# A change to a kernel

A Trainium2 kernel in raw Bass. Each change is traced through the code before it is run; then its result is given, and at the end why.

## The inputs

From the reference program:

~~~python
D_MODEL = 1024
BATCH = 1
SEQ = 1024
DEPTH = 2
DEC_BATCH = 8
DEC_SEQ = 4
PAST_LEN = 2048
PAGE_SIZE = 128
D_MIX = D_MODEL
H_A = 4
W_A = (3 * D_MIX) // 8
DV_A = W_A // H_A
DK_A = DV_A // 2
CHUNK_A = 128
POOL_WINDOWS = (2, 4, 8, 16)
G_B = 4
W_B = D_MIX // 4
CG_B = W_B // G_B
POOL_HIST = 15
DH_C = 64
W_C = D_MIX - W_A - W_B
H_C = W_C // DH_C
Q_BLOCK = 128
D_FF = 4 * D_MODEL
EPS = 1e-6
FGATE_BIAS_C = 3.0
IN_SIZES = (H_A * DK_A, H_A * DK_A, W_A, H_A, H_A, W_A, W_B, W_C, W_C, W_C, H_C)
N_IN = H_A * DK_A * 2 + W_A * 2 + H_A * 2 + W_B + W_C * 3 + H_C
kernel_name = "hymba_mlstm_pool_fox_decode_step"
_drawn_inputs = setup_inputs
def setup_inputs(seed: int = 0) -> dict:
    key = jax.random.key(seed)
    ks = jax.random.split(key, 26)
    f32 = jnp.float32
    def nrm(k, shape, s):
        return jax.random.normal(k, shape, f32) * s
    n_pages = PAST_LEN // PAGE_SIZE
    n_phys = (5 * DEC_BATCH * n_pages + 3) // 4
    page_table = jax.random.permutation(ks[0], n_phys)[:DEC_BATCH * n_pages].reshape(DEC_BATCH, n_pages).astype(jnp.int32)
    off_fa = col_offset(4)
    off_fc = col_offset(10)
    gate_off = jnp.zeros((N_IN,), f32)
    gate_off = gate_off.at[off_fa:off_fa + H_A].set(jnp.linspace(3.0, 6.0, H_A))
    gate_off = gate_off.at[off_fc:off_fc + H_C].set(FGATE_BIAS_C)
    return {
        "x_prompt": nrm(ks[1], (BATCH, SEQ, D_MODEL), 1.0),
        "x_sample": nrm(ks[2], (DEC_BATCH, DEC_SEQ, D_MODEL), 1.0),
        "c_prompt": nrm(ks[3], (BATCH, D_MODEL), 1.0),
        "c_sample": nrm(ks[4], (DEC_BATCH, D_MODEL), 1.0),
        "cache_k": nrm(ks[5], (DEPTH, n_phys, PAGE_SIZE, H_C, DH_C), 1.0),
        "cache_v": nrm(ks[6], (DEPTH, n_phys, PAGE_SIZE, H_C, DH_C), 1.0),
        "cache_logf": jax.nn.log_sigmoid(nrm(ks[7], (DEPTH, n_phys, PAGE_SIZE, H_C), 1.0) + FGATE_BIAS_C),
        "page_table": page_table,
        "state_C": nrm(ks[8], (DEPTH, DEC_BATCH, H_A, DV_A, DK_A), 0.1),
        "state_n": nrm(ks[9], (DEPTH, DEC_BATCH, H_A, DK_A), 0.1),
        "state_m": nrm(ks[10], (DEPTH, DEC_BATCH, H_A), 0.5),
        "state_pool": nrm(ks[11], (DEPTH, DEC_BATCH, POOL_HIST, W_B), 1.0),
        "w_ada": nrm(ks[12], (DEPTH, D_MODEL, 6 * D_MODEL), 0.5 * D_MODEL ** -0.5),
        "b_ada": nrm(ks[13], (DEPTH, 6 * D_MODEL), 0.02),
        "g_norm1": 1.0 + nrm(ks[14], (DEPTH, D_MODEL), 0.05),
        "g_norm2": 1.0 + nrm(ks[15], (DEPTH, D_MODEL), 0.05),
        "w_in": nrm(ks[16], (DEPTH, D_MODEL, N_IN), D_MODEL ** -0.5),
        "b_in": nrm(ks[17], (DEPTH, N_IN), 0.02) + gate_off[None, :],
        "g_head_a": 1.0 + nrm(ks[18], (DEPTH, H_A, DV_A), 0.05),
        "w_pool": nrm(ks[19], (DEPTH, G_B, CG_B, CG_B), CG_B ** -0.5),
        "s_pool": 1.0 + nrm(ks[20], (DEPTH, W_B), 0.1),
        "w_out": nrm(ks[21], (DEPTH, D_MIX, D_MODEL), D_MIX ** -0.5),
        "w_up": nrm(ks[22], (DEPTH, D_MODEL, D_FF), D_MODEL ** -0.5),
        "w_down": nrm(ks[23], (DEPTH, D_FF, D_MODEL), D_FF ** -0.5),
        "g_final": 1.0 + nrm(ks[24], (D_MODEL,), 0.05),
    }
def setup_inputs(seed=0):
    import zlib
    import numpy as np
    out = dict(_drawn_inputs(seed))
    spreads = {}
    factors = {'cache_logf': 4.945, 'g_head_a': 8.0, 's_pool': 3.16}
    for name, (base, spread) in spreads.items():
        noise = np.random.default_rng([zlib.crc32(name.encode()), seed]).standard_normal(out[name].shape)
        drawn = base * np.exp(spread * noise) if base else spread * noise
        out[name] = __import__('jax').numpy.asarray(drawn.astype(out[name].dtype))
    for name, factor in factors.items():
        out[name] = (out[name] * factor).astype(out[name].dtype)
    return out
~~~

## The kernel

This version passes the check below. Parts that the changes do not touch are left out, as marked.

~~~python
import numpy as np
import concourse.bass as bass
from concourse import mybir
from concourse.alu_op_type import AluOpType as ALU
F32, F32R, I32, BF16 = mybir.dt.float32, mybir.dt.float32r, mybir.dt.int32, mybir.dt.bfloat16
ACT = mybir.ActivationFunctionType
AXX = mybir.AxisListType.X
P = 128
LAYERS, DM, DFF = 2, 1024, 4096
SEQ, NB, NT = 1024, 8, 4
NS = NB * NT
TOK = SEQ + NS
NCH, CW = 3, TOK // 3
KT = DM // P
CH = SEQ // P
TT = CH + 1
HA, DK, DV = 4, 48, 96
HC, DH = 6, 64
HIST = 15
PAGES, PG = 16, 128
PAST = PAGES * PG
# ... lines 22 to 24 left out
QA, KA, VA, GT, OA, U, QC, KC, VC, NF = 0, 2, 4, 7, 8, 11, 13, 16, 19, 22
# ... lines 26 to 32 left out
CONST, NCONST = columns([("ident", P), ("tri", P), ("ones", P), ("head", HC * P), ("pair", 2 * P), ("rep", 32),
# ... lines 34 to 38 left out
def trunk(nc, xT, cT, consts, suffix, params, g_final, w_first, first_params, w_ada, next_params, w_in, w_out, w_ff, state, hist, kv, lfT, pages,
# ... lines 40 to 47 left out
    def tile(name, shape, offset, dt=F32):
        made[name] = made.get(name, 0) + 1
        assert made[name] == 1
        return nc.alloc_sbuf_tensor_at(name, shape, dt, offset=offset)
    ROW = TOK * 4
    con = tile("con", [P, NCONST], region(NCONST * 4))
# ... lines 54 to 62 left out
    T0 = region(4 * ROW + 128)
# ... lines 64 to 67 left out
    F = tile("F", [P, NF, TOK], F0)
# ... lines 69 to 84 left out
    PS = nc.alloc_psum_tensor("PS", [P, 8, 512], F32)
# ... lines 86 to 91 left out
    def c(name, rows=P):
        return con[0:rows, CONST[name]]
# ... lines 94 to 105 left out
        def link(ins):
            n[0] += 1
            ins.then_inc(done, 1)
            eng.wait_ge(done, base + n[0])
# ... lines 110 to 160 left out
    def spread_roots(pe, N):
        pe.wait_ge(N["inverted"], 1)
        for half in range(2):
            for g in (half, 2 + half):
                r = slice(32 * g, 32 * g + 32)
                last = nc.tensor.matmul(PS[:, 6 + g // 2, NQ * half:NQ * (half + 1)], con[r, CONST["head"]][:, 0:P], rr[r, 0:NQ],
                                        start=True, stop=True, skip_group_check=True)
            if half == 0:
                last = nc.tensor.matmul(PS[:, 5, 480:512], con[0:32, CONST["head"]][:, 0:P], rr[0:32, NQ:NQ + NS], start=True, stop=True,
                                        skip_group_check=True)
            last.then_inc(N["spread"], 1)
            pe.wait_ge(N["spread"], half + 1)
# ... lines 173 to 176 left out
    def modulate(act, N, sc, sh):
        for k in range(KT):
# ... lines 179 to 182 left out
            nc.scalar.activation(aH[:, k, 0:SEQ], t[:], ACT.Copy).then_inc(N["high"], 1)
    def scale_rows(dve, N, sc, sh):
        link = chain_on(dve, N["chain"])
        def lower_half(k):
            dve.wait_ge(N["high"], k + 1)
            nc.vector.tensor_tensor(aL[:, k, 0:SEQ], plain[k % 4][:], aH[:, k, 0:SEQ].bitcast(F32), ALU.subtract).then_inc(N["low"], 1)
        def sample_columns():
# ... lines 190 to 196 left out
            nc.vector.tensor_tensor(aL[:, :, SEQ:TOK], few[:], aH[:, :, SEQ:TOK].bitcast(F32), ALU.subtract).then_inc(N["few"], 1)
# ... lines 198 to 208 left out
    def stream(name, source, spot=lambda n: n % 2, home=lambda n: (whi[n % 2], wlo[n % 2]), freed=lambda n: NCH * (n - 1) if n >= 2 else 0, landed_before=0):
        loaded = [sem(f"{name}_loaded{i}") for i in range(2)]
        s = {n: sem(f"{name}_{n}") for n in ("high", "split", "done", "room", "used")}
# ... lines 212 to 218 left out
        def split_high(pool, n):
# ... lines 220 to 222 left out
            nc.gpsimd.tensor_copy(home(n)[0][:], raw[spot(n)][:]).then_inc(s["high"], 1)
        def split_low(dve, n):
            wh, wl = home(n)
            dve.wait_ge(s["high"], n + 1)
            nc.vector.tensor_tensor(wl[:], raw[spot(n)][:], wh[:].bitcast(F32), ALU.subtract).then_inc(s["split"], 1)
        return s, load, split_high, split_low
    def part_product(p, part, k, high, low, home=None):
# ... lines 230 to 234 left out
    def panel(pe, s, n, high, low, beside=None, after=None):
# ... lines 236 to 246 left out
    def panel_by_tile(pe, s, n, high, low, tile_ready, beside=None, after=None):
# ... lines 248 to 295 left out
    with nc.Block() as block:
        @block.sync
        def _(sp):
# ... lines 299 to 311 left out
            sp.dma_start(con[:], consts).then_inc(i_con, 16)
# ... lines 313 to 370 left out
        def _(pe):
            def rows(i):
# ... lines 373 to 396 left out
            for i in range(BLOCKS):
                rows(i)
# ... lines 399 to 460 left out
        S = {}
        at = base
        for key, n in (("sums0", 2 * CW), ("sums1", CW), ("square0", 2 * CW), ("square1", 2 * CW), ("roots0", CW // 2), ("roots1", CW // 4)):
# ... lines 464 to 474 left out
    def phase_norm(S, N, first, dest, sc, sh):
# ... lines 476 to 488 left out
        def spread(pe, ph):
            w = WIDE[ph] // 4
            pe.wait_ge(N["inverted"], first + ph + 1)
            for half in range(2):
                for g in (half, 2 + half):
                    r = slice(32 * g, 32 * g + 32)
                    out = PS[:, 3 + g // 2, w * half:w * half + w] if ph == 0 else PS[:, 6 + g // 2, P + w * half:P + w * half + w]
                    last = nc.tensor.matmul(out, con[r, CONST["head"]][:, 0:P], S[f"roots{ph}"][r, :], start=True, stop=True, skip_group_check=True)
                last.then_inc(N["spread"], 1)
                pe.wait_ge(N["spread"], 2 * (first + ph) + half + 1)
# ... lines 499 to 513 left out
        def high(act, ph, k):
            act.wait_ge(N["scaled"], KT * (first + ph) + k + 1)
            nc.scalar.activation(dh[:, k, prompt(ph)], buffer(ph, k)[:, 0:tokens(ph)], ACT.Identity, bias=mod[:, sh + k, 0:1]).then_inc(N["high"], 1)
        def low(dve, ph, k):
            dve.wait_ge(N["high"], KT * (first + ph) + k + 1)
            r = prompt(ph)
            nc.vector.scalar_tensor_tensor(dl[:, k, r], buffer(ph, k)[:, 0:tokens(ph)], mod[:, sh + k, 0:1], dh[:, k, r].bitcast(F32),
                                           ALU.add, ALU.subtract).then_inc(N["low"], 1)
        def samples(dve, link):
# ... lines 523 to 530 left out
            nc.vector.tensor_tensor(dl[:, :, SEQ:TOK], few_[:], dh[:, :, SEQ:TOK].bitcast(F32), ALU.subtract).then_inc(N["few"], 1)
# ... lines 532 to 540 left out
        return sums, spread, root, invert, scale, high, low, finish
    ORDER = PANEL_ROWS
    NPAN = len(ORDER)
    START = 9
    UNITS = [(ch, P) for ch in range(CH)] + [(CH, NS)]
    row_at = lambda r: F0 + r * ROW
    vC = tile("vC", [P, TT, HC * DH], aH0 + 13984)
# ... lines 548 to 553 stand in the diff
    w2, w4, w8 = [tile(f"window{i}", [P, TOK], row_at(18 + i)) for i in range(3)]
    ext = tile("ext", [P, 2, NB, HIST + NT], row_at(21))
    e2 = [tile(f"e{i}", [P, NB, HIST + NT], row_at(21) + 1216 + 640 * i) for i in range(4)]
    tail = tile("tail", [P, 2, HIST], row_at(21) + 1216 + 4 * 640)
    unit0 = row_at(VC)
    qz = tile("qz", [P, 2, 2, P], unit0)
    qs = [tile(f"qs{i}", [P, 2, P], unit0 + 2048 + 1024 * i) for i in range(2)]
    vA = [tile(f"vA{i}", [P, HA, DV + 1], unit0 + 4096 + 1568 * i) for i in range(2)] + [tile("vAs", [P, HA, DV + 1], T0 + 3 * ROW + 2048)]
    num = [tile(f"num{i}", [P, HA, DV + 1], unit0 + 7232 + 1568 * i) for i in range(2)] + [tile("nums", [P, HA, DV + 1], T0 + 2 * ROW + 1792)]
    wK = [tile("wK", [P, 2 * P], unit0 + 10368), tile("wKs", [P, 2 * P], T0 + 2 * ROW + 512)]
# ... lines 564 to 569 left out
    heads = [tile("heads", [P, HA, DV], kept0 + 2208), tile("headss", [P, HA, DV], T0 + 3 * ROW)]
    assert 2208 + 1536 <= 4096
    C0 = tile("C0", [P, 2 * NB, DV + 1], F0)
    wKb = tile("wKb", [P, NB, 2 * P], row_at(KA))
    qB = tile("qB", [P, HA, NB * (NS + NT)], T0 + ROW)
    qss = tile("qss", [P, 2, NS], T0 + 2 * ROW + 1536)
    def projection(l):
# ... lines 577 to 587 left out
        S = {n: sem(f"unit_{n}") for n in names}
# ... lines 589 to 593 left out
        Z = F[:, GT, :]
        ada_loaded = [sem(f"ada_loaded{i}") for i in range(3)]
        ada_rows, ada_taken, ada_folded, ada_moved, ada_clean = (sem(f"ada_{n}") for n in ("rows", "taken", "folded", "moved", "clean"))
# ... lines 597 to 610 left out
        with nc.Block() as block:
            @block.sync
            def _(sp):
# ... lines 614 to 616 left out
                with nc.allow_non_contiguous_dma(reason="rows of 15"):
# ... lines 618 to 648 left out
                sp.dma_start(o_k[bass.ds(l, 1)].rearrange("a p b n -> (a p) b n"), F[:, KC:KC + 3, :]).then_inc(late_store, 16)
# ... lines 650 to 655 left out
                sp.dma_start(o_v[bass.ds(l, 1)].rearrange("a p b n -> (a p) b n"), F[:, VC:VC + 3, :]).then_inc(row_store, 16)
                sp.wait_ge(late_store, 64)
            @block.gpsimd
            def _(pool):
# ... lines 660 to 665 left out
                if begun:
                    pool.sem_inc(s["high"], 2)
# ... lines 668 to 674 left out
                pool.wait_ge(s["high"], 3)
                pool.wait_ge(s["room"], NCH)
                nc.gpsimd.tensor_copy(F[32:32 + HA, GT, :], F[96:96 + HA, QA, :]).then_inc(gated, 1)
                pool.wait_ge(gated, 1)
                nc.gpsimd.tensor_copy(F[0:HA, GT, :], F[32:32 + HA, QA, :]).then_inc(gated, 1)
                pool.wait_ge(gated, 2)
                pool.wait_ge(s["room"], 2 * NCH)
                nc.gpsimd.tensor_copy(F[64:64 + HC, GT, :], F[32:32 + HC, QA + 1, :]).then_inc(gated, 1)
# ... lines 683 to 706 left out
            def _(pe):
# ... lines 708 to 751 left out
                        last = nc.tensor.matmul(PS[0:n, 4, h * P:h * P + n], con[0:HA, CONST["head"]][:, h * P:h * P + n],
                                                Mrow[0:HA, t0:t0 + n], start=True, stop=True)
# ... lines 754 to 862 left out
                nc.tensor.matmul(PS[:, 6, 0:3 * P], ident, con[:, CONST["head"]][:, 0:3 * P], start=True, stop=True).then_inc(ada_clean, 1)
# ... lines 864 to 889 left out
            def _(act):
                def emptied(n, part):
                    r = ORDER[n]
                    act.wait_ge(s["done"], NCH * n + part + 1)
                    nc.scalar.activation(F[:, r, part * CW:(part + 1) * CW], PS[:, part, 0:CW], ACT.Sigmoid if OA <= r < OA + 3 else ACT.Identity,
                                         scale=con[:, CONST["scale"].start + r:CONST["scale"].start + r + 1],
                                         bias=par[:, PARAM["b_in"].start + r:PARAM["b_in"].start + r + 1]).then_inc(s["room"], 1)
                def emptied_first(n):
                    r = ORDER[n]
                    act.wait_ge(s["done"], 5 + n)
                    nc.scalar.activation(three(F[:, r, :]), banks(n), ACT.Identity, scale=con[:, CONST["scale"].start + r:CONST["scale"].start + r + 1],
                                         bias=par[:, PARAM["b_in"].start + r:PARAM["b_in"].start + r + 1]).then_inc(s["room"], NCH)
                def pool_moved(j):
                    act.wait_ge(pooled, j + 1)
                    nc.scalar.activation(three(F[:, U + j, :]), PS[:, 3:6, 0:CW], ACT.Identity, scale=par[:, PARAM["pool"]][:, j:j + 1]).then_inc(mixed_pool, 1)
                def query(u):
# ... lines 906 to 910 left out
                    for e in range(2):
                        r = slice(64 * e, 64 * e + 64)
                        last = nc.scalar.activation(qz[r, :, e, 0:n], F[r, QA:QA + 2, ch * P:ch * P + n], ACT.Copy)
# ... lines 914 to 1009 left out
            def _(dve):
                link = chain_on(dve, chain)
                def log_forget():
                    dve.wait_ge(logs_done, 3)
                    link(nc.vector.tensor_scalar(lf[:], Z, 0.0, None, ALU.min))
                    link(nc.vector.tensor_tensor(lf[:], lf[:], logs[:], ALU.subtract))
# ... lines 1016 to 1024 left out
                    link(nc.vector.tensor_tensor(R3[0:HA, :], F[0:HA, GT, :], Brow[0:HA, :], ALU.subtract))
                def maxima():
                    g = R3[0:HA, :]
                    dve.wait_ge(rows_done, 1)
                    link(nc.vector.tensor_tensor_scan(F[0:HC, GT, 0:SEQ], Mrow[0:HC, 0:SEQ], LC[0:HC, 0:SEQ], 0.0, ALU.mult, ALU.add))
                    link(nc.vector.tensor_tensor_scan(Mrow[0:HA, 0:SEQ], g[:, 0:SEQ], g[:, 0:SEQ], 0.0, ALU.max, ALU.max))
                    m0 = par[0:HA, PARAM["m0"]]
                    for t in range(NT):
# ... lines 1033 to 1038 stand in the diff
                    link(nc.vector.tensor_tensor(w[:, 0:SEQ].rearrange("p (b t) -> p b t", b=CH), pro(R3), end(pro(Mrow), CH, P), ALU.subtract))
                    nc.vector.tensor_tensor(w[:, SEQ:TOK].rearrange("p (b t) -> p b t", b=NB), sam(R3), end(sam(Mrow), NB, NT),
                                            ALU.subtract).then_inc(rows_done, 1)
                    link(nc.vector.tensor_scalar(arow[0:HA, 0:P], Mrow[0:HA, 0:P], -1.0, None, ALU.mult))
                    link(nc.vector.tensor_tensor(pro(arow)[:, 1:CH], pro(Mrow)[:, 0:CH - 1, P - 1:P].to_broadcast([HA, CH - 1, P]),
                                                 pro(Mrow)[:, 1:CH], ALU.subtract))
                    nc.vector.tensor_tensor(sam(arow), per_token(m0), sam(Mrow), ALU.subtract).then_inc(rows_done, 1)
                def window(dst, src, step, rows, n):
                    link(nc.vector.tensor_copy(dst[rows, 0:step], src[rows, 0:step]))
                    link(nc.vector.tensor_tensor(dst[rows, step:n], src[rows, step:n], src[rows, 0:n - step], ALU.add))
                def window_ext(dst, src, step, first, rows):
                    link(nc.vector.tensor_tensor(dst[rows, :, first:], src[rows, :, first:], src[rows, :, first - step:HIST + NT - step], ALU.add))
                def averages(j):
                    if j == 0:
                        dve.wait_ge(s["room"], 4 * NCH)
                        dve.wait_ge(pool_load, 32)
                        for i in range(2):
                            link(nc.vector.tensor_copy(ext[:, i, :, HIST:], F[:, U + i, SEQ:TOK].rearrange("p (b t) -> p b t", b=NB)))
                        nc.vector.tensor_copy(tail[:], F[:, U:U + 2, SEQ - HIST:SEQ]).then_inc(tails, 1)
                    u, ue = F[:, U + j, :], ext[:, j]
# ... lines 1059 to 1073 left out
                    for rows, w, we in parts:
                        wd = con[rows, CONST["width"]][:, j:j + 1]
                        cnt = con[rows, CONST["count"]][:, 16 * j:16 * j + 16]
                        link(nc.vector.tensor_tensor(w[rows, 0:16], w[rows, 0:16], cnt, ALU.mult))
                        link(nc.vector.scalar_tensor_tensor(ubar[j][rows, 0:SEQ], w[rows, 0:SEQ], wd, u[rows, 0:SEQ], ALU.mult, ALU.subtract))
                        link(nc.vector.scalar_tensor_tensor(ubar[j][rows, SEQ:TOK].rearrange("p (b t) -> p b t", b=NB),
                                                            we[rows, :, HIST:], wd, ue[rows, :, HIST:], ALU.mult, ALU.subtract))
                    dve.sem_inc(averaged, 1)
                def clip(u):
# ... lines 1083 to 1087 left out
                    for h in range(HA):
                        last = nc.vector.tensor_scalar(E[u % 2][0:n, h * P:h * P + n], PS[0:n, 4, h * P:h * P + n],
                                                       cols[0:n, ch, 0, h:h + 1], 0.0, ALU.subtract, ALU.max)
                    last.then_inc(S["clipped"], 1)
                def keys(u):
# ... lines 1093 to 1100 left out
                    if u == CH:
# ... lines 1102 to 1104 left out
                        m_ = con[0:n, CONST["batch"]].rearrange("p (b o) -> p b o", o=1).to_broadcast([n, NB, 2 * P])
                        last = nc.vector.tensor_tensor(wKb[0:n], k_, m_, ALU.mult)
                    last.then_inc(S["keys"], 1)
                def scale_query(u):
# ... lines 1109 to 1111 left out
                    if u < CH:
                        nc.vector.tensor_tensor(qs[u % 2][:], F[:, QA:QA + 2, ch * P:ch * P + n], f_, ALU.mult)
                        nc.vector.tensor_copy(alast[:, :, ch:ch + 1], f_[:, :, n - 1:n]).then_inc(S["scaled"], 1)
                        return
                    link(nc.vector.tensor_tensor(qss[:], F[:, QA:QA + 2, SEQ:TOK], f_[:, :, 0:NS], ALU.mult))
# ... lines 1117 to 1125 left out
                def weigh(u):
# ... lines 1127 to 1130 left out
                    if u == CH:
                        m_ = con[0:n, CONST["block"]].rearrange("p (o t) -> p o t", o=1).to_broadcast([n, HA, NS])
# ... lines 1133 to 1179 left out
                def join(u):
                    ch, n = UNITS[u]
                    dve.wait_ge(S["heads"], u + 1)
                    for j in range(3):
                        last = nc.vector.tensor_scalar(F[:, VA + j, ch * P:ch * P + n], PS[:, 3 if u == CH else 4, j * P:j * P + n],
                                                       par[:, PARAM["head"]][:, j:j + 1], None, ALU.mult)
# ... lines 1186 to 1205 left out
                for n in range(START, NPAN):
# ... lines 1207 to 1230 left out
                    if u == CH + 1:
                        dve.wait_ge(S["joined"], CH)
                        for j in range(3):
                            link(nc.vector.tensor_tensor(F[:, OA + j, 0:SEQ], F[:, OA + j, 0:SEQ], F[:, VA + j, 0:SEQ], ALU.mult))
# ... lines 1235 to 1240 left out
                link(nc.vector.tensor_tensor(F[:, OA:OA + 3, SEQ:TOK], F[:, OA:OA + 3, SEQ:TOK], F[:, VA:VA + 3, SEQ:TOK], ALU.mult))
# ... lines 1242 to 1245 left out
    MIX = (OA, OA + 1, OA + 2, U, U + 1, QC, QC + 1, QC + 2)
    PAIRS, QW = HC // 2, PAST // 4 + NT
    GP = 4
    STEPS = PAGES // GP
    VC0 = F0 + VC * ROW
    Fb = tile("Fb", [P, 2, SEQ], VC0)
# ... lines 1252 to 1258 stand in the diff
    KVp = [tile(f"KVp{i}", [P, 2 * HC * DH], a) for i, a in enumerate(kv0)]
    RING = len(kv0) // GP
    D0 = aH0 + 2 * 3072
    LFb = [tile(f"LFb{i}", [P, QW], D0 + 2080 * i) for i in range(3)]
    picked = tile("picked", [P, HC, DH], D0 + 6240)
    lowest = tile("lowest", [P, 4, 2], D0 + 7776)
# ... lines 1265 to 1270 left out
    T1 = T0 + ROW
    Qb = tile("Qb", [P, NB, 3, 32], T1)
    PTs = [tile(f"PTs{i}", [P, GP, P], T1 + 3072 + 2048 * i) for i in range(2)]
    PN = tile("PN", [P, NB, NS], T1 + 7168)
    PTn = [tile(f"PTn{i}", [NS, P], T1 + 8192 + 512 * i) for i in range(2)]
    OsB = tile("OsB", [P, NB, DH], T1 + 9216)
    Sel = tile("Sel", [P, NB, HC * NT], T1 + 11264)
    cum = tile("cum", [HC, NB, NT], T1 + 12032)
    share = tile("share", [NB, P], T1 + 12160)
# ... lines 1280 to 1285 stand in the diff
    chunks = lambda u: units[u][1] // 4 + 1
    LAST = 3 * NB - 1
    assert LAST + 2 == NU + 1
    slots = []
    def page_number(sp, n):
        return sp.value_load(ptab[0:1, n:n + 1], min_val=0, max_val=kv.shape[1] - 1)
    first_numbers = {}
# ... lines 1293 to 1295 left out
    def slot_table():
        def take(key, owner):
            slots.append((key, owner))
        for i in range(NU + 2):
            if i < NU and i % CH == 0:
                for half in range(2):
                    for e in range(2):
                        take(("forget", i // CH, e, half), "act" if e else "dve")
# ... lines 1304 to 1320 left out
            if i >= LAST:
                take((("stats",), ("weights",), ("picked",))[i - LAST], "dve")
    slot_table()
    index = {key: i for i, (key, _) in enumerate(slots)}
    emptied = [sum(o == owner for _, o in slots[:i + 1]) for i, (_, owner) in enumerate(slots)]
    bank = {key: 4 + i % 4 for i, (key, _) in enumerate(slots)}
    piece = {}
    for u in range(NU):
        for e in range(2):
            for a in range(chunks(u)):
                piece[u, e, a] = len(piece)
# ... lines 1332 to 1338 stand in the diff
        lfl = [sem(f"fox_sums{i}") for i in range(3)]
        kvl = [sem(f"fox_kv{i}") for i in range(RING)]
        hp = lambda e: slice(64 * e, 64 * e + 64)
        def is_full(eng, key):
            eng.wait_ge(S["filled"], index[key] + 1)
        def is_empty(eng, key):
# ... lines 1345 to 1349 left out
        with nc.Block() as block:
            @block.sync
            def _(sp):
                def sums_of(b):
                    rows = past_sums[bass.ds(l, 1), :, b].rearrange("a r (o n) -> (a r) o n", o=1).to_broadcast([32, NT, PAST // 4])
                    sp.dma_start(LFb[b % 3][:, 0:QW - NT], rows).then_inc(lfl[b % 3], 16)
# ... lines 1356 to 1362 left out
                for i in range(STEPS, NB * STEPS):
                    b, step = divmod(i, STEPS)
                    if step == 0 and b >= 3:
                        is_full(sp, ("past turned", b - 3))
# ... lines 1367 to 1369 left out
                    if i >= RING:
                        sp.wait_ge(S["past_mixed"], i - RING + 1)
                    for n in pages_of(i):
                        page_in(sp, l, n, numbers[n])
                is_full(sp, ("turned", NU - 2, 1, chunks(NU - 2) - 1))
                for n in range(2):
# ... lines 1376 to 1381 stand in the diff
                nc.gpsimd.memset(LFn[:], BIG).then_inc(S["zero"], 1)
                nc.gpsimd.memset(PN[:], 0.0).then_inc(S["zero"], 1)
                nc.gpsimd.tensor_copy(cum[:], LC[0:HC, SEQ:TOK].rearrange("p (b t) -> p b t", b=NB)).then_inc(S["cumulated"], 1)
                pool.wait_ge(S["zero"], 3)
                for j in range(3):
                    for e in range(2):
                        r = hp(e)
                        h = 2 * j + e
                        nc.gpsimd.tensor_copy(Qb[r, :, j, h * NT:(h + 1) * NT], F[r, QC + j, SEQ:TOK].rearrange("p (b t) -> p b t", b=NB))\
# ... lines 1391 to 1398 left out
                for i in range(NU):
                    b, part = divmod(i, 3)
                    if i == 0:
                        is_empty(pool, ("new",))
                        fill(0)
                    if part == 0:
                        pool.wait_ge(S["past_exp"], b + 1)
# ... lines 1406 to 1411 stand in the diff
                    nc.gpsimd.tensor_copy(whi[n][:], raw[n][:]).then_inc(out_high, 1)
# ... lines 1413 to 1424 stand in the diff
                        pe.wait_ge(S["low"], 2 * i)
                    n = (qb + 1) * P
                    for half in range(qb // 4 + 1):
                        m = min(512, n - 512 * half)
                        for e in range(2):
                            nc.tensor.matmul(PS[:, 2 * e + half, 0:m], F[hp(e), QC + j, qb * P:(qb + 1) * P],
                                             F[hp(e), KC + j, 512 * half:512 * half + m], start=True, stop=half < qb // 4)
                    if i == 0:
                        pe.wait_ge(S["masks"], 2)
                    for e in range(2):
                        nc.tensor.matmul(PS[:, 2 * e + qb // 4, m - P:m], one_hot[:], future[:], start=False, stop=True).then_inc(S["qk"], 1)
                def turn(u):
                    for e in range(2):
                        pe.wait_ge(S["exp"], 2 * u + e + 1)
                        for a in range(chunks(u)):
                            key = ("turned", u, e, a)
                            has_room(pe, key)
                            for k in range(4 * a, min(4 * a + 4, units[u][1] + 1)):
                                last = nc.tensor.transpose(PS[:, bank[key], (k % 4) * P:(k % 4 + 1) * P], Trow[u % 2][e][:, k * P:(k + 1) * P], ident)
                            last.then_inc(S["filled"], 1)
                def mixed(u):
# ... lines 1446 to 1448 left out
                    if u + 1 < NU:
                        turn_inverse(u + 1, bank[key])
                    if (u + 2) % 3 == 1 and (u + 2) // 3 < NB:
                        new_turned((u + 2) // 3, bank[key])
                    for k in range(qb + 1):
                        for e in range(2):
                            if k % 4 == 0:
                                is_empty(pe, ("turned", u, e, k // 4))
                            last = nc.tensor.matmul(PS[hp(e), bank[key], 0:P], vC[:, k, (2 * j + e) * DH:(2 * j + e + 1) * DH],
                                                    PT[piece[u, e, k // 4] % 6][:, k % 4, :], start=k == 0, stop=k == qb, skip_group_check=True)
                    last.then_inc(S["filled"], 1)
                def new():
# ... lines 1461 to 1464 left out
                    nc.tensor.matmul(PS[96:128, bank[key], 0:NS], con[0:HC, CONST["rep"]], cum[:].rearrange("p b t -> p (b t)"),
                                     start=True, stop=False, skip_group_check=True)
                    for b in range(NB):
                        for j in range(3):
                            last = nc.tensor.matmul(PS[96:128, bank[key], NT * b:NT * b + NT], Qb[:, b, j, :],
                                                    F[:, KC + j, SEQ + NT * b:SEQ + NT * b + NT], start=False, stop=j == 2, skip_group_check=True)
                    last.then_inc(S["filled"], 1)
                def scores(b):
                    key = ("scores", b)
                    has_room(pe, key)
                    for step in range(STEPS):
                        i = b * STEPS + step
                        pe.wait_ge(kvl[i % RING], 16 * GP * (i // RING + 1))
                        for j in range(3):
                            for q in range(GP):
                                last = nc.tensor.matmul(PS[32 * q:32 * q + 32, bank[key], step * PG:(step + 1) * PG], Qb[:, b, j, :],
                                                        KVp[GP * (i % RING) + q][:, j * PG:(j + 1) * PG],
                                                        start=j == 0, stop=j == 2, skip_group_check=True)
                    last.then_inc(S["filled"], 1)
                def past_turned(b):
# ... lines 1485 to 1487 left out
                    for step in range(STEPS):
                        last = nc.tensor.transpose(PS[:, bank[key], step * P:(step + 1) * P], LFb[b % 3][:, step * PG:(step + 1) * PG], ident)
                    last.then_inc(S["filled"], 1)
                    if b == 0:
                        key = ("new turned", b)
                        has_room(pe, key)
                        turn_inverse(0, bank[key])
                        new_turned(b, bank[key]).then_inc(S["filled"], 1)
# ... lines 1496 to 1503 left out
                def past_mixed(b):
# ... lines 1505 to 1507 left out
                    for step in range(STEPS):
                        i = b * STEPS + step
                        for q in range(GP):
                            last = nc.tensor.matmul(PS[32 * q:32 * q + 32, bank[key], 0:HC * DH], PTs[b % 2][:, step, 32 * q:32 * q + 32],
                                                    KVp[GP * (i % RING) + q][:, HC * DH:2 * HC * DH], start=step == 0,
                                                    stop=step == STEPS - 1 and q < GP - 1, skip_group_check=True)
                        last.then_inc(S["past_mixed"], 1)
                    pe.wait_ge(S["new_out"], b + 1)
                    nc.tensor.matmul(PS[96:128, bank[key], 0:HC * DH], PTn[b % 2][:, 96:128], vC[0:NS, CH, :], start=False, stop=True,
                                     skip_group_check=True).then_inc(S["filled"], 1)
                def turn_stats():
# ... lines 1519 to 1521 left out
                    nc.tensor.transpose(PS[0:NB, bank[key], 0:P], low[:, 0:NB], ident)
                    nc.tensor.transpose(PS[0:NB, bank[key], P:2 * P], low[:, NB:2 * NB], ident).then_inc(S["filled"], 1)
                def turn_weights():
                    key = ("weights",)
                    has_room(pe, key)
                    pe.wait_ge(S["weights"], 1)
                    nc.tensor.transpose(PS[:, bank[key], 0:NB], share[:], ident[0:NB, 0:NB]).then_inc(S["filled"], 1)
                def pick():
                    key = ("picked",)
                    has_room(pe, key)
                    pe.wait_ge(S["selected"], NB + 1)
                    for b in range(NB):
                        for e in range(2):
                            sel = Sel[:, b, :].rearrange("p (j e t) -> p e j t", j=3, e=2)[:, e]
                            last = nc.tensor.matmul(PS[hp(e), bank[key], 12 * b:12 * b + 12], OsB[:, b, :], sel,
                                                    start=True, stop=True, skip_group_check=True)
                    last.then_inc(S["filled"], 1)
                for i in range(NU + 2):
                    if i < NU:
                        if i % CH == 0:
                            forget(i // CH)
                        query_key(i)
                    b, part = divmod(i, 3)
                    if b < NB and part == 2:
                        past_mixed(b)
# ... lines 1547 to 1562 left out
            def turned_copy(eng, copy, name, u):
                for e in range(2):
                    for a in range(chunks(u)):
                        key = ("turned", u, e, a)
                        if slots[index[key]][1] == name:
                            is_full(eng, key)
                            at_ = piece[u, e, a]
                            if at_ >= 6:
                                is_full(eng, ("mixed", piece_user[at_ - 6]))
                            m = min(4, units[u][1] + 1 - 4 * a)
                            copy(PT[at_ % 6][:, 0:m, :], PS[:, bank[key], 0:m * P].rearrange("p (k n) -> p k n", k=m)).then_inc(S[name], 1)
            @block.vector
            def _(dve):
                link = chain_on(dve, S["chain"])
                def forget(j):
                    for half in range(2):
# ... lines 1579 to 1584 left out
                        nc.vector.tensor_copy(Fb[:, 0, half * 512:(half + 1) * 512], PS[:, bank[key], :]).then_inc(S["dve"], 1)
# ... lines 1586 to 1624 left out
                def mixed(u):
# ... lines 1626 to 1633 left out
                    nc.vector.tensor_tensor(F[:, QC + j, qb * P:(qb + 1) * P], PS[:, bank[key], 0:P], norms[u % 2][:], ALU.mult).then_inc(S["dve"], 1)
                def past_mixed(b):
                    key = ("past mixed", b)
                    is_full(dve, key)
                    if b:
                        dve.wait_ge(S["selected"], b)
# ... lines 1640 to 1643 left out
                    nc.vector.tensor_reduce(OsB[:, b, :], picked[:].rearrange("p h d -> p d h"), axis=AXX, op=ALU.add).then_inc(S["selected"], 1)
                def gather_stats():
                    key = ("stats",)
                    is_full(dve, key)
                    nc.vector.tensor_copy(both[:], PS[0:NB, bank[key], 0:2 * P].rearrange("p (a n) -> p a n", a=2)).then_inc(S["dve"], 1)
                    is_empty(dve, key)
                    link(nc.vector.tensor_reduce(top[:], both[:, 0, :].rearrange("p (q r) -> p r q", q=4), axis=AXX, op=ALU.min))
                    nc.vector.tensor_tensor(four(share[:]), wide_top, four(both[:, 0, :]), ALU.subtract).then_inc(S["gap"], 1)
                    dve.wait_ge(S["share"], 1)
# ... lines 1653 to 1655 left out
                    nc.vector.tensor_tensor(four(share[:]), four(share[:]), wide_top, ALU.mult).then_inc(S["weights"], 1)
                def pick_weights():
# ... lines 1658 to 1661 left out
                    nc.vector.tensor_tensor(Sel[:], k_, w_, ALU.mult).then_inc(S["selected"], 1)
                    dve.wait_ge(S["selected"], NB + 1)
# ... lines 1664 to 1671 left out
                for i in range(NU + 2):
# ... lines 1673 to 1681 left out
                    if i == 1:
                        is_full(dve, ("new turned", 0))
                        new_turned(0, bank["new turned", 0])
                        take_inverse(0, bank["new turned", 0]).then_inc(S["dve"], 1)
# ... lines 1686 to 1698 left out
                    if i == LAST + 2:
                        is_full(dve, ("mixed", max(u for at_, u in enumerate(piece_user) if at_ % 6 < 2)))
                        dve.wait_ge(out_high, 1)
                        nc.vector.tensor_tensor(wlo[0][:], raw[0][:], whi[0][:].bitcast(F32), ALU.subtract).then_inc(out_split, 1)
                        picked_out()
            @block.scalar
            def _(act):
                copy = lambda out, in_: nc.scalar.activation(out, in_, ACT.Copy)
                def forget(j):
                    for half in range(2):
# ... lines 1709 to 1714 left out
                        copy(Fb[:, 1, half * 512:(half + 1) * 512], PS[:, bank[key], :]).then_inc(S["act"], 1)
# ... lines 1716 to 1725 left out
                def past_turned(b):
# ... lines 1727 to 1730 left out
                    copy(PTs[b % 2][:], PS[:, bank[key], :].rearrange("p (k n) -> p k n", k=GP)).then_inc(S["act"], 1)
                for i in range(NU + 2):
# ... lines 1733 to 1745 left out
                    if i == LAST:
                        act.wait_ge(S["gap"], 1)
                        nc.scalar.activation(share[:], share[:], ACT.Exp).then_inc(S["share"], 1)
    def out_and_mlp(l):
# ... lines 1750 to 1781 left out
        reload, high, late_high, mixed, chain, residual, stored = (sem(f"out_{n}") for n in
# ... lines 1783 to 1788 left out
        ada_rows, ada_taken, ada_folded, ada_moved, ada_clean, nxt_loaded = (sem(f"ada_{n}") for n in ("rows", "taken", "folded", "moved", "clean", "next"))
# ... lines 1790 to 1795 left out
        with nc.Block() as block:
# ... lines 1797 to 1823 left out
            def _(pool):
                def mix_high(part, k):
                    nc.gpsimd.tensor_copy(hH[:, k, cut(part)], F[:, MIX[k], cut(part)]).then_inc(late_high, 1)
# ... lines 1827 to 1926 left out
            def _(act):
# ... lines 1928 to 1969 left out
                for k in range(KT):
                    nc.scalar.activation(hH[:, k, cut(0)], F[:, MIX[k], cut(0)], ACT.Copy).then_inc(high, 1)
# ... lines 1972 to 1991 left out
            def _(dve):
# ... lines 1993 to 2005 left out
                def mix_low(part, k):
                    if part:
                        dve.wait_ge(late_high, KT * (part - 1) + k + 1)
                    else:
                        dve.wait_ge(high, k + 1)
                    nc.vector.tensor_tensor(hL[:, k, cut(part)], F[:, MIX[k], cut(part)], hH[:, k, cut(part)].bitcast(F32), ALU.subtract).then_inc(mixed, 1)
# ... lines 2012 to 2044 left out
                def by_phases(run):
                    _, _, _, invert, scale, _, low, _ = (mid, end)[run]
                    final = run and last_layer
                    rows = final_rows(0)
                    for ph in range(2):
                        for j in range(KT):
# ... lines 2051 to 2056 left out
                            for k in beside:
                                next(rows) if final else scale(dve, 0, k)
# ... lines 2059 to 2081 left out
                for g in range(FF_GROUPS):
                    for j in range(KT):
# ... lines 2084 to 2091 left out
                        nc.vector.tensor_tensor(aL[:, j, :], t, aH[:, j, :].bitcast(F32), ALU.subtract).then_inc(s["used"], 1)
# ... lines 2093 to 2124 left out
def input_columns():
# ... lines 2126 to 2132 left out
    for t, o, n in ((OA, 5, 384), (VA, 2, 384), (U, 6, 256), (QC, 7, 384), (KC, 8, 384), (VC, 9, 384)):
# ... lines 2134 to 2136 left out
    return idx
def constants():
    c = np.zeros((P, NCONST), np.float32)
    p, n = np.arange(P)[:, None], np.arange(P)[None]
    c[:, CONST["ident"]] = p == n
    c[:, CONST["tri"]] = np.where(n > p, BIG, 0)
    c[:, CONST["ones"]] = 1.0 / DM
# ... lines 2144 to 2149 stand in the diff
        c[h, at:at + 64] = 1
    t = np.arange(NS)[None]
    c[:, CONST["block"]] = p // NT == t // NT
    c[:, CONST["later"]] = np.where(np.arange(NT)[None] > p % NT, BIG, 0)
    c[:, CONST["batch"]] = p // NT == np.arange(NB)[None]
    for j in range(2):
        w = np.where(p < 64, (2, 8)[j], (4, 16)[j])
        t = np.arange(16)[None]
        c[:, CONST["count"].start + 16 * j:CONST["count"].start + 16 * j + 16] = w / np.minimum(w, t + 1)
        c[:, CONST["width"].start + j] = 1 / w[:, 0]
    s = np.ones(NF)
    s[KA:KA + 2] = DK ** -0.5
    s[QC:QC + 3] = -DH ** -0.5
    c[:, CONST["scale"]] = s
    c[:, CONST["eps"]] = EPS
    c[:, CONST["fold"]] = p % 32 == np.arange(9)[None]
    c[:, CONST["own"]] = (p % 32) // NT == np.arange(HC)[None]
    c[:, CONST["pick"]] = p % 32 == np.arange(HC * NT)[None]
# ... lines 2168 to 2171 left out
def kernel(**a):
# ... lines 2173 to 2176 left out
    rows = np.concatenate([a["x_prompt"].reshape(SEQ, DM), a["x_sample"].reshape(NS, DM)])
# ... lines 2178 to 2184 left out
    for name, v in (("b_in", b_in), ("b_ada", a["b_ada"]), ("g2", a["g_norm2"]),
                    ("head", a["g_head_a"].reshape(L, -1)), ("pool", a["s_pool"])):
# ... lines 2187 to 2207 left out
    ins = {
        "xT": feature_major(rows), "cT": feature_major(np.concatenate([a["c_prompt"], a["c_sample"]])),
# ... lines 2210 to 2251 left out
~~~

## The check

Each version is built for the chip and then run in the instruction-level simulator with its race detector on. The run must end, and the outputs must be finite and agree with the reference within bounds. A version can fail by a data race, a semaphore race, a deadlock, NaN or inf, wrong values, a read of memory that it has not written, or a refusal by the build. The simulator fills memory that was never written with NaN and refuses most reads of bytes that still belong to an earlier tile.

## Change 1, to the kernel above

~~~diff
--- before.py
+++ after.py
@@ -548,6 +548,8 @@
     small0 = aH0 + 13984 + TT * HC * DH * 4
     R3, Brow, mtrow, logs, lf = [tile(name, [P, TOK], row_at(r)) for r, name in enumerate(("R3", "Brow", "mtrow", "logs", "lf"), QC)]
     LC, Mrow, arow = [tile(name, [P, TOK], T0 + r * ROW) for r, name in enumerate(("LC", "Mrow", "arow"))]
+    forget_parts = tile("forget_parts", [P, TOK], row_at(GT), F32R)
+    forget_high = tile("forget_high", [P, TOK], row_at(QC + 4), F32R)
     E = [tile(f"E{s}", [P, 4 * P], T0 + 3 * ROW + 2048 * s) for s in range(2)]
     mid_rows = tile("mid_rows", [P, 3 * P], T0 + 3 * ROW)
     ubar = [tile(f"ubar{j}", [P, TOK], row_at(16 + j)) for j in range(2)]
@@ -1033,6 +1035,10 @@
                         before = m0 if t == 0 else sam(Mrow)[:, :, t - 1]
                         link(nc.vector.tensor_tensor(sam(Mrow)[:, :, t], before, sam(R3)[:, :, t], ALU.max))
                     link(nc.vector.tensor_tensor(mtrow[0:HA, :], Brow[0:HA, :], Mrow[0:HA, :], ALU.add))
+                    whole, high = F[0:HC, GT, 0:SEQ], forget_high[0:HC, 0:SEQ]
+                    link(nc.vector.tensor_copy(high, whole))
+                    link(nc.vector.tensor_tensor(forget_parts[32:32 + HC, 0:SEQ], whole, high.bitcast(F32), ALU.subtract))
+                    link(nc.vector.tensor_copy(forget_parts[0:HC, 0:SEQ], high.bitcast(F32)))
                     def end(view, n, width):
                         return view[:, :, width - 1:width].to_broadcast([HA, n, width])
                     w = R3[32:32 + HA, :]
@@ -1252,7 +1258,6 @@
     Trow = [[tile(f"Trow{s}{e}", [P, SEQ], W0 + 4096 * (2 * s + e)) for e in range(2)] for s in range(2)]
     PT = [tile(f"PT{i}", [P, 4, P], a) for i, a in enumerate([W0 + 16384 + 2048 * i for i in range(4)] + [VC0 + 8192, VC0 + 10240])]
     assert 8192 + 4096 <= 3 * ROW
-    Frow = F[0:HC, GT, 0:SEQ]
     early = (15, 16, 17, 18, 20)
     kv0 = [small0 + 3072 * i for i in early + tuple(i for i in range(22) if i not in early)] + [aH0 + 3072 * i for i in range(2)]
     assert small0 + 22 * 3072 + 1600 <= F0 + GT * ROW
@@ -1280,6 +1285,7 @@
     LFn = tile("LFn", [P, NB, NT], T0 + 4 * ROW)
     one_hot = tile("one_hot", [P, P], T0, BF16)
     future = tile("future", [P, P], T0 + 256, BF16)
+    row_spread = tile("row_spread", [32 + HC, 2 * P], T0 + 512, F32R)
     norms = [tile(f"norms{i}", [P, P], T0 + 2112 + 512 * i) for i in range(2)]
     units = [(j, qb) for j in range(PAIRS) for qb in (0, 7, 2, 5, 1, 6, 3, 4)]
     NU = len(units)
@@ -1332,7 +1338,7 @@
     piece_user = [u for u, e, a in piece]
     def attention(l):
         names = ("filled", "act", "dve", "qk", "low", "exp", "inverted", "new_out", "chain", "zero", "query", "cumulated", "fill", "min", "past_exp", "pad",
-                 "past_mixed", "gap", "share", "weights", "selected", "masks")
+                 "past_mixed", "gap", "share", "weights", "selected", "masks", "rows")
         S = {n: sem(f"fox_{n}") for n in names}
         values_out = sem("in_rows_out")
         out_loaded, out_high, out_split = [sem(f"ff_loaded{n}") for n in range(2)], sem("ff_high"), sem("ff_split")
@@ -1376,6 +1382,12 @@
                     sp.dma_start(raw[n][:], w_out[l * KT + n]).then_inc(out_loaded[n], 16)
             @block.gpsimd
             def _(pool):
+                def spread_rows(j):
+                    if j:
+                        for e in range(2):
+                            is_full(pool, ("forget", j - 1, e, 1))
+                    nc.gpsimd.tensor_copy(row_spread[:], c("head", 32 + HC)[:, 2 * j * P:(2 * j + 2) * P]).then_inc(S["rows"], 1)
+                spread_rows(0)
                 nc.gpsimd.tensor_copy(one_hot[:], ident).then_inc(S["masks"], 1)
                 nc.gpsimd.tensor_copy(future[:], c("tri")).then_inc(S["masks"], 1)
                 nc.gpsimd.memset(Qb[:], 0.0).then_inc(S["zero"], 1)
@@ -1406,6 +1418,8 @@
                         nc.gpsimd.tensor_copy(PN[:, b, NT * b:NT * b + NT], LFb[b % 3][:, QW - NT:QW]).then_inc(S["pad"], 1)
                     if part == 1 and b + 1 < NB:
                         fill(b + 1)
+                    if i in (2, CH + 2):
+                        spread_rows(i // CH + 1)
                 for n in range(2):
                     pool.wait_ge(out_loaded[n], 16)
                     is_full(pool, ("turned", NU - 1, n, chunks(NU - 1) - 1))
@@ -1413,12 +1427,13 @@
             @block.tensor
             def _(pe):
                 def forget(j):
+                    pe.wait_ge(S["rows"], j + 1)
                     for half in range(2):
                         for e in range(2):
                             key = ("forget", j, e, half)
                             has_room(pe, key)
-                            nc.tensor.matmul(PS[:, bank[key], :], con[0:HC, CONST["head"]][:, (2 * j + e) * P:(2 * j + e + 1) * P],
-                                             F[0:HC, GT, half * 512:(half + 1) * 512], start=True, stop=True).then_inc(S["filled"], 1)
+                            nc.tensor.matmul(PS[:, bank[key], :], row_spread[:, e * P:(e + 1) * P], forget_parts[0:32 + HC, half * 512:(half + 1) * 512],
+                                             start=True, stop=True).then_inc(S["filled"], 1)
                 def query_key(i):
                     j, qb = units[i]
                     if i:
@@ -2144,6 +2159,7 @@
     c[::32, CONST["head"].start:CONST["head"].start + P] = 1
     for h in range(HC):
         c[h, CONST["head"].start + h * P:CONST["head"].start + (h + 1) * P] = 1
+        c[32 + h, CONST["head"].start + h * P:CONST["head"].start + (h + 1) * P] = 1
         c[h, CONST["rep"].start + h * NT:CONST["rep"].start + (h + 1) * NT] = 1
     for h in range(HA):
         at = CONST["pair"].start + (h // 2) * P + 64 * (h % 2)
~~~

### Trace

1. The hunks, in order.
- Two F32R tiles: `forget_parts` at `row_at(GT)` (row 7 of `F`), `forget_high` at `row_at(QC + 4)` (row 17).
- `maxima()` on VectorE gains three linked instructions: copy `whole` to `high`; `whole - high` into `forget_parts[32:38]`; `high` into `forget_parts[0:6]`.
- The name `Frow` is removed.
- F32R tile `row_spread`, `[38, 256]`, at `T0 + 512`.
- New semaphore `fox_rows`.
- GpSimd `spread_rows(j)`: waits on `filled`, copies `head` columns, increments `rows`; first call at block start.
- Further calls at `i` = 2 and 10.
- TensorE `forget(j)` waits `rows >= j + 1` and contracts over 38 partitions of `row_spread` and `forget_parts`.
- `constants()` sets `head` rows 32 to 37.

2. The constant. `c[::32, head.start:head.start + P] = 1` makes rows 0, 32, 64, 96 ones in the first 128 columns. The new line sets row `32 + h` in block `h`; for block 0 that is row 32, already one. `spread_roots` and `spread` read `con[r, head][:, 0:P]`, block 0 only, which is therefore unchanged. The unit matmul reads `con[0:HA, head]`, rows 0 to 3, untouched.

3. One printed reader takes all 128 rows: `matmul(PS[:, 6, 0:3 * P], ident, con[:, head][:, 0:3 * P]).then_inc(ada_clean, 1)`. Its output gains ones at partition 33 (columns 128 to 255) and 34 (256 to 383). Does anything consume them? The users of `ada_clean` are left out, so this is not decided.

4. Selector values. For pair `j`, `row_spread` holds blocks `2j` and `2j + 1` on rows 0 to 37. For head `h = 2j + e` the ones sit on rows `h` and `32 + h`; rows 6 to 31 are zero in every block. For j = 0, e = 0: rows 0 and 32. For j = 2, e = 1: rows 5 and 37. The product is high plus low, provided rows 6 to 31 of the moving operand are finite.

5. Bytes of `row_spread`: 256 × 4 = 1024, from `T0 + 512` to `T0 + 1536`. `future` ends at `T0 + 512` (256 + 128 × 2); `norms` starts at `T0 + 2112`. These bytes are columns 128 to 383 of `LC`. In the attention block the printed read of `LC` is `LC[0:HC, SEQ:TOK]`, bytes 4096 to 4224, clear of the tile. The scan reading `LC[0:HC, 0:SEQ]` belongs to the earlier projection block.

6. Semaphore `rows`. Calls: `spread_rows(0)`; at i = 2, `2 // 8 + 1 = 1`; at i = 10, `10 // 8 + 1 = 2`. `forget` runs at i = 0, 8, 16 and waits for 1, 2, 3. Can the copy for j = 1 overwrite weights still in use? It follows `is_full(pool, ("forget", 0, e, 1))` for both e; the last key has index 3, so `filled >= 4`, an increment attached to the matmul itself. The Trainium skill (TensorE: Matmul & The Clock Gate) states that matmuls complete in program order, so all four are done. The second increment of `rows` therefore follows TensorE's first wait.

7. A cycle? TensorE at i = 8 needs GpSimd past i = 2. Before that, the printed GpSimd waits are `zero >= 3` on its own memsets, `is_empty(pool, ("new",))`, `past_exp >= 1` of batch 0, and at i = 2 the `is_full` on `("forget", 0, e, 1)`. At i = 10 it has waited `past_exp >= 4` (i = 9, b = 3) and `("forget", 1, e, 1)`, filled at TensorE's i = 8; TensorE needs the result only at 16. The placement of `scores(3)` is left out; the printed lines show no cycle.

8. `forget_high`. Row 17 is `lf`: `enumerate((...), QC)` gives R3 13, Brow 14, mtrow 15, logs 16, lf 17. It is also `ubar[1]` at `row_at(16 + 1)`. `lf` is written in `log_forget`; the printed part of `maxima` after the insertion reads `R3`, `Mrow`, `m0`, not `lf`. `ubar[1]` is written by VectorE in `averages`. The call order of `maxima` and `averages` is left out. The write of `high` is linked before both of its reads.

9. Legality of the subtraction. `whole` and `high.bitcast(F32)` both start at partition 0, the output at partition 32. The Trainium skill (VectorE: DVE Perf Modes) puts the refusal NCC_IBIR297 on SBUF inputs whose start partitions differ; these agree. Output partitions 32 to 37 of row 7 overlap the gate copy `F[32:32 + HA, GT, :]`, read through `Z` in `log_forget`; ScalarE's reads are counted by `logs_done`, which VectorE waits on there. The third instruction overwrites `whole` after the linked subtraction has read it.

10. Who writes the bytes the new matmul reads, under the name `forget_parts`? The read is `forget_parts[0:38, half * 512:(half + 1) * 512]`. The writes are `forget_parts[32:38, 0:SEQ]` and `forget_parts[0:6, 0:SEQ]`. Partitions 6 to 31, 26 of the 38, are never written under that name. The old matmul read only `F[0:HC, GT, ...]`, six partitions that the scan wrote.

11. What do partitions 6 to 31 of row 7 hold? The printed writes into `F[.., GT, ..]` are the three GpSimd copies (partitions 32 to 35, 0 to 3, 64 to 69) and the scan (0 to 5). None touches 6 to 31. `log_forget` reads `Z = F[:, GT, :]` on all 128 partitions in the passing kernel, so those bytes were written as `F` earlier, in lines left out. They are then data of tile `F`, not unwritten memory, which makes NaN from zero times NaN the less likely outcome.

12. The consequence. The first `forget(0)` matmul, layer 0, half 0, e = 0, reads those 26 partitions through `forget_parts` while they still belong to `F`. The check refuses most reads of bytes that still belong to an earlier tile. The zero rows of `row_spread` cancel the values but do not remove the read. A second concern: those partitions enter an F32R matmul without an F32R producer, and the contraction has 38 rows; whether the build refuses either, the Trainium skill does not say.

13. Remaining places. No printed line uses `Frow`. The next layer writes row 7 as `F` again before `Z` is read, by the same lines as before. No new space is taken, as all three tiles overlay existing regions. The matmul output stays `PS[:, bank, :]`, 512 columns with `start=True, stop=True`.

14. Weighing. The read of `forget_parts[6:32]` happens on every schedule, at the first matmul of the attention block, and ranks first. A build refusal over F32R provenance would come earlier but rests on no printed rule. The `ada_clean` output and the sharing of row 17 are undecided possibilities. Against the finding stands the reading that `F` and its overlays are treated as plain aliases of written bytes, in which case the zeros give correct values. The forecast is a refused read of bytes still owned by `F`.

Verdict before the run: it reads memory that it has not written, or goes out of bounds (chance of passing: 42 in 100).

### Result

The version read memory that it had not written, or went out of bounds.

~~~text
RuntimeError: Attempt to read data for sbuf tensor forget_parts_509 (id: 117) accessed memory that's potentially conflicting with
  - F_59 (line 51, 
~~~

## Why change 1 failed

Another version passed the same check. Against the failing version:

~~~diff
--- before.py
+++ after.py
@@ -1038,6 +1038,7 @@
                     whole, high = F[0:HC, GT, 0:SEQ], forget_high[0:HC, 0:SEQ]
                     link(nc.vector.tensor_copy(high, whole))
                     link(nc.vector.tensor_tensor(forget_parts[32:32 + HC, 0:SEQ], whole, high.bitcast(F32), ALU.subtract))
+                    link(nc.vector.memset(forget_parts[0:32, 0:SEQ].bitcast(F32), 0.0))
                     link(nc.vector.tensor_copy(forget_parts[0:HC, 0:SEQ], high.bitcast(F32)))
                     def end(view, n, width):
                         return view[:, :, width - 1:width].to_broadcast([HA, n, width])
~~~

The new `forget(j)` matmul reads `forget_parts[0:32 + HC, ...]`, 38 partitions. `maxima()` writes that tile only on partitions 32 to 37 (the subtraction) and 0 to 5 (the last copy). Partitions 6 to 31, 26 in all, are never written under that name. The tile lies at `row_at(GT)`, inside `F`, so those bytes still belong to `F`. The rule comes from the check and the message, not from a skill page: most reads of bytes that still belong to an earlier tile are refused, this matmul's among them. The message names `forget_parts_509` and `F_59` but no instruction; the matmul is the only printed reader of that tile, and likely its first issue fails. The passing kernel was protected because it read `F[0:HC, GT, ...]`, six partitions that the scan wrote, under the name `F`.

The repair's `memset(forget_parts[0:32, 0:SEQ].bitcast(F32), 0.0)` is linked after the subtraction has read `whole` and before the high part is copied into partitions 0 to 5. All 38 partitions are then written over all 1024 columns read. This cures the fault: the 26 filler partitions hold zeros whatever lay there before.

Harm on a chip is unsettled: rows 6 to 31 of `row_spread` are zero, so finite leftovers cancel and only NaN or inf would spread, and the writer of those bytes is left out (not run).

The trace in hindsight. Step 10 decided it by counting 26 unwritten partitions of 38; step 12 followed them to the refusal. Step 11 inferred an earlier write under `F` in left-out lines; the message confirms `F` as owner. Steps 3, 7 and 8 stopped at left-out lines. The result removes step 14's alias reading and step 12's doubt about a build refusal, since the failing version was built and ran. The passing version keeps the changed `head` rows under the `ada_clean` matmul, the sharing of row 17 and the waits on `rows`, so none of these fails the check; the chip was not run.

To carry over. When a change lays a new tile name over an existing region and widens a matmul's contraction, list the partitions the matmul reads and find a write under the new name for each. Zero rows in the other operand do not remove the read.
